# A change to a kernel

A Trainium2 kernel in Tile for eight cores. Each change is traced through the code before it is run; then its result is given, and at the end why.

## The inputs

From the reference program:

~~~python
D_MODEL = 1024
BATCH = 1
SEQ = 1024
DEPTH = 1
CHUNK = 64
D_MIX = D_MODEL
CONV_WIDTH = D_MIX // 2
CONV_GROUPS = 8
CONV_K = 3
HGRN_WIDTH = D_MIX - CONV_WIDTH
HGRN_HEADS = 4
HGRN_DK = HGRN_WIDTH // HGRN_HEADS
HGRN_DV = HGRN_WIDTH // HGRN_HEADS
N_PROJ_SLOTS = 7
PROJ_WIDTH = 3 * CONV_WIDTH + 4 * HGRN_WIDTH
MEM_LEN = 256
XATTN_HEADS = 4
XATTN_HEAD_DIM = D_MODEL // XATTN_HEADS
N_GROUPS = 4
EXPERTS_PER_GROUP = 4
N_EXPERTS = N_GROUPS * EXPERTS_PER_GROUP
TOPK_IN_GROUP = 2
D_EXPERT = D_MODEL // 2
EPS = 1e-6
kernel_name = "hymba_conv_hgrn2_xattn_hiermoe_block"
_drawn_inputs = setup_float32
def setup_float32(seed: int = 0) -> dict:
    key = jax.random.key(0)
    ks = jax.random.split(key, 24)
    f32 = jnp.float32
    def nrm(k, shape, scale):
        return jax.random.normal(k, shape, f32) * scale
    def gain(k, shape):
        return 1.0 + 0.02 * jax.random.normal(k, shape, f32)
    return {
        "x": jax.random.normal(ks[0], (BATCH, SEQ, D_MODEL), f32),
        "mem": jax.random.normal(ks[1], (BATCH, MEM_LEN, D_MODEL), f32),
        "mix_norm": gain(ks[2], (DEPTH, D_MODEL)),
        "w_in": nrm(ks[3], (DEPTH, D_MODEL, PROJ_WIDTH), D_MODEL ** -0.5),
        "conv_w": nrm(ks[4], (DEPTH, CONV_K, CONV_WIDTH), CONV_K ** -0.5),
        "hgrn_lb": jax.random.normal(ks[5], (DEPTH + 1, HGRN_WIDTH), f32),
        "hgrn_norm": gain(ks[6], (DEPTH, HGRN_WIDTH)),
        "w_out": nrm(ks[7], (DEPTH, D_MIX, D_MODEL), D_MIX ** -0.5),
        "xattn_norm": gain(ks[8], (DEPTH, D_MODEL)),
        "mem_norm": gain(ks[9], (DEPTH, D_MODEL)),
        "w_q": nrm(ks[10], (DEPTH, D_MODEL, D_MODEL), D_MODEL ** -0.5),
        "w_kv": nrm(ks[11], (DEPTH, D_MODEL, 2 * D_MODEL), D_MODEL ** -0.5),
        "w_o": nrm(ks[12], (DEPTH, D_MODEL, D_MODEL), D_MODEL ** -0.5),
        "ffn_norm": gain(ks[13], (DEPTH, D_MODEL)),
        "w_group": nrm(ks[14], (DEPTH, D_MODEL, N_GROUPS), D_MODEL ** -0.5),
        "b_group": nrm(ks[15], (DEPTH, N_GROUPS), 0.01),
        "w_expert": nrm(ks[16], (DEPTH, D_MODEL, N_EXPERTS), D_MODEL ** -0.5),
        "b_expert": nrm(ks[17], (DEPTH, N_EXPERTS), 0.01),
        "w_gate": nrm(ks[18], (DEPTH, N_EXPERTS, D_MODEL, D_EXPERT), D_MODEL ** -0.5),
        "w_up": nrm(ks[19], (DEPTH, N_EXPERTS, D_MODEL, D_EXPERT), D_MODEL ** -0.5),
        "w_down": nrm(ks[20], (DEPTH, N_EXPERTS, D_EXPERT, D_MODEL), D_EXPERT ** -0.5),
        "final_norm": gain(ks[21], (D_MODEL,)),
    }
def setup_float32(seed=0):
    import zlib
    import numpy as np
    out = dict(_drawn_inputs(seed))
    spreads = {}
    factors = {'hgrn_norm': 3.512,
     'xattn_norm': 7.599,
     'mem_norm': 8.0,
     'ffn_norm': 2.733,
     'b_group': 64.0,
     'b_expert': 24.082,
     'final_norm': 7.539}
    for name, (base, spread) in spreads.items():
        noise = np.random.default_rng([zlib.crc32(name.encode()), seed]).standard_normal(out[name].shape)
        drawn = base * np.exp(spread * noise) if base else spread * noise
        out[name] = __import__('jax').numpy.asarray(drawn.astype(out[name].dtype))
    for name, factor in factors.items():
        out[name] = (out[name] * factor).astype(out[name].dtype)
    return out
def setup_inputs():
    return {k: jnp.asarray(v).astype(jnp.bfloat16) for k, v in setup_float32(0).items()}
~~~

## The kernel

This version passes the check below.

~~~python
import numpy as np
import concourse.bass as bass
from concourse import mybir
BF = mybir.dt.bfloat16
FH = mybir.dt.float16
F32 = mybir.dt.float32
ALU = mybir.AluOpType
ACT = mybir.ActivationFunctionType
AX = mybir.AxisListType
GROUP = [list(range(8))]
CORES = ("core_a", "core_b", "hbm")
EPS = 1e-6
CAP = 32
TAGS = {
    "t4": "memT0 memT1 h1T EA memin mf0 mf1 h1f hid sil og xs0 xs1 ys0 ys1 x1 x2",
    "t2": "ez uu ff lbt lb oml EDq EDk Xq Xk sg ccs cva wo wq wqT of lbr",
    "t1": "kk kT qT qs vv ks X1 X2 X3 qe ssend yb EL disp wdisp wtmp wdT hnr idf",
    "hx": "h1 h1l h2 h3 h3n cvt mh00 mh01 mh10 mh11 gv vw h2T h3T pe pT yT",
    "xys": "lfh qw",
}
TAG_BUFS = {"t4": 8, "t2": 8, "t1": 10, "hx": 4, "xys": 1}
def input_shard_spec():
    return {
        "x": (None, CORES, None),
        "w_q": (None, "hbm", ("core_a", "core_b")),
        "w_o": (None, ("core_a", "core_b"), "hbm"),
        "w_gate": (None, CORES, None, None),
        "w_up": (None, CORES, None, None),
        "w_down": (None, CORES, None, None),
    }
def _decay_matrices():
    u = np.arange(128)[:, None]
    t = np.arange(128)[None, :]
    mats = []
    for blk in (128, 64, 32):
        base = (t // blk) * blk
        mid = base + blk // 2
        late = t >= mid
        q = late & (u >= mid) & (u <= t)
        k = (~late) & (u > t) & (u < mid)
        mats.append((q | k).astype(np.float16))
    mats.append((u <= t).astype(np.float16))
    m = (t // 16) * 16 + 7
    d = ((u > m) & (u <= t)).astype(np.float16) - ((u > t) & (u <= m)).astype(np.float16)
    mats.append(d)
    mats.append((u > t).astype(np.float16))
    mats.append((u < t).astype(np.float16))
    mats.append(np.eye(128, dtype=np.float16))
    s32 = np.arange(128)[:, None] % 32
    t32 = np.arange(32)[None, :]
    mats.append((s32 <= t32).astype(np.float16))
    return np.concatenate(mats, axis=1)
def _core_table():
    tab = np.zeros((8, 16), np.float32)
    for c in range(8):
        tab[c, :c] = 1.0
        if c:
            tab[c, 8 + c - 1] = 1.0
    return tab
def kernel(tc, ins, outs):
    nc = tc.nc
    out = outs[0]
    pid = nc.partition_id()
    head = nc.snap(pid // 2) if hasattr(nc, "snap") else pid // 2
    consts = nc.inline_tensor(_decay_matrices(), "cmats")
    coretab = nc.inline_tensor(_core_table(), "coretab")
    E = mybir.EngineType
    with tc.tile_pool(name="sb", bufs=1) as sb, tc.tile_pool(name="wp", bufs=7) as wp, tc.tile_pool(
        name="ps", bufs=6, space=bass.MemoryType.PSUM
    ) as psp:
        tags = {}
        for tag, names in TAGS.items():
            for n in names.split():
                tags[n] = tag
        def T(shape, dt, name):
            if name in tags:
                return sb.tile(shape, dt, name=name, tag=tags[name], bufs=TAG_BUFS[tags[name]])
            return sb.tile(shape, dt, name=name)
        def PS(dt=F32):
            return psp.tile([128, 512 if dt == F32 else 1024], dt, name="ps", tag="ps", bufs=6)
        def RES(name):
            return psp.tile([128, 512], F32, name=name, tag="res", bufs=2)
        blall = T([128, 8, 4], F32, "blall")
        Sall = T([128, 8, 512], FH, "Sall")
        uall = T([128, 8, 8], FH, "uall")
        Gall = [T([128, 8, 512], FH, "Gall%d" % i) for i in range(2)]
        VWall = T([128, 8, 1024], FH, "VWall")
        xrecv = [T([128, 8, 256], FH, "xrecv%d" % i) for i in range(2)]
        yrecv = [T([128, 2, 1024], FH, "yrecv%d" % e) for e in range(2)]
        oall = VWall[:].bitcast(BF)
        DEP = mybir.DependencyInfo(mybir.DependencyClass.Sync, mybir.DependencyReason.DATA)
        chain = []
        def big(dst, src, behind=None):
            d = nc.sync.dma_start(out=dst, in_=src)
            if behind is not None:
                tc.add_manual_dep(d.ins, behind.name, DEP, reason="leave the queues to the send")
            if len(chain) >= 3:
                tc.add_manual_dep(d.ins, chain[-3].ins.name, DEP, reason="pace the weight loads")
            chain.append(d)
            return d
        V = nc.vector
        A = nc.scalar
        P = nc.gpsimd
        with tc.manual_schedule(engines={E.PE, E.Activation, E.DVE, E.Pool, E.SP}), tc.collective(
            replica_groups=GROUP,
            shared_outs=[t[:] for t in (blall, Sall, uall, *Gall, VWall, *xrecv, *yrecv)],
            sems=11,
        ) as cc:
            sb_, ss_, su_, sg0, sg1, sv_, sx0, sx1, sy0, sy1, so_ = cc.sems
            def last():
                t = cc.last_trigger
                return t.ins if hasattr(t, "ins") else t
            def bcast(dst, src, sem, pat="R p f -> S p R f", kind="repeat", after=None):
                cc.remote_dma_broadcast_einops(dst, src, remote_sem=sem, **{kind: pat})
                if after is not None:
                    tc.add_manual_dep(last(), after.ins.name, DEP, reason="send behind the weight loads")
                cc.wait_inc(sem, 16, acquire=[dst])
            A.preload_act_table_set("natural_log_exp_and_others")
            xin = T([128, 1024], BF, "xin")
            nc.sync.dma_start(out=xin[:], in_=ins["x"][0])
            rows = {}
            def row(i, n):
                s = ins[n][0:1, :] if len(ins[n].shape) == 2 else ins[n][:].unsqueeze(0)
                rows[i] = sb.tile([128, 1024], BF, name="row%d" % i, tag="row", bufs=3)
                nc.sync.dma_start(out=rows[i][:], in_=s.broadcast_to([128, 1024]))
            row(0, "mix_norm")
            cm = T([128, 8 * 128 + 32], FH, "cm")
            nc.sync.dma_start(out=cm[:], in_=consts[:, :])
            ident = cm[:, 896:1024]
            mask32 = cm[:, 1024:1056]
            win = ins["w_in"][0].rearrange("(k p) c -> p k c", p=128)
            W = {}
            def load_slot(nm, s):
                W[nm] = wp.tile([128, 8, 512], BF, name="w_" + nm, tag="wbig")
                for i in range(2):
                    big(W[nm][:, i * 4 : i * 4 + 4, :], win[:, i * 4 : i * 4 + 4, s * 512 : (s + 1) * 512])
            load_slot("hf", 4)
            lbr = T([128, 2, 512], BF, "lbr")
            for i in range(2):
                nc.sync.dma_start(out=lbr[:, i, :], in_=ins["hgrn_lb"][i : i + 1, :].broadcast_to([128, 512]))
            load_slot("hq", 3)
            load_slot("hi", 5)
            memin = T([128, 2, 1024], BF, "memin")
            big(memin[:], ins["mem"][0].rearrange("(a p) d -> p a d", p=128))
            row(1, "mem_norm")
            wkv = wp.tile([128, 2, 8, 256], BF, name="wkv", tag="wbig")
            kvsrc = ins["w_kv"][0].rearrange("(k p) c -> p k c", p=128)
            big(wkv[:, 0], kvsrc[:, :, bass.ds(head * 256, 256)])
            wq = T([128, 4, 256], BF, "wq")
            big(wq[:], ins["w_q"][0].rearrange("(k p) c -> p k c", p=128))
            load_slot("cc", 1)
            load_slot("cx", 2)
            load_slot("hg", 6)
            hnr = T([128, 512], BF, "hnr")
            nc.sync.dma_start(out=hnr[:], in_=ins["hgrn_norm"][0:1, :].broadcast_to([128, 512]))
            row(2, "xattn_norm")
            cwr = T([12, 128], BF, "cwr")
            nc.sync.dma_start(out=cwr[:], in_=ins["conv_w"][0].rearrange("j (a c) -> (j a) c", c=128))
            load_slot("cb", 0)
            big(wkv[:, 1], kvsrc[:, :, bass.ds(head * 256 + 1024, 256)])
            wo = T([128, 2, 512], BF, "wo")
            big(wo[:], ins["w_o"][0].rearrange("(k p) c -> p k c", p=128))
            wout = [wp.tile([128, 4, 1024], BF, name="wout%d" % i, tag="wbig") for i in range(2)]
            wosrc = ins["w_out"][0].rearrange("(k p) c -> p k c", p=128)
            for i in range(4):
                if i == 3:
                    wlast = chain[-1]
                big(wout[i // 2][:, 2 * (i % 2) : 2 * (i % 2) + 2, :], wosrc[:, 2 * i : 2 * i + 2, :])
            msk = T([128, 16], F32, "msk")
            P.dma_start(out=msk[:], in_=coretab[bass.ds(pid, 1), :].broadcast_to([128, 16]))
            epsb = T([128, 2], F32, "epsb")
            V.memset(epsb[:, 0:1], EPS)
            V.memset(epsb[:, 1:2], 1.0)
            one = epsb[:, 1:2]
            Amat = T([128, 4, 128], FH, "Amat")
            V.memset(Amat[:], 0.0)
            zero = Amat[:].rearrange("p h t -> p (h t)")
            iot = T([128, CAP], F32, "iot")
            P.iota(iot[:], pattern=[[1, CAP]], base=-1000, channel_multiplier=0, allow_small_or_imprecise_dtypes=True)
            ident_bf = T([128, 128], BF, "ident_bf")
            P.tensor_copy(ident_bf[:], ident)
            junk = T([128, 1024], BF, "junk")
            idf = T([128, 128], F32, "idf")
            P.tensor_copy(idf[:], ident)
            MM = nc.tensor.matmul
            def warm(p, n):
                for _ in range(n):
                    MM(p[:], lhsT=zero[:, 0:128], rhs=zero, start=True, stop=True)
            def rstd(src, nm):
                ss = T([128, 1], F32, "ss_" + nm)
                A.activation(junk[:], src, ACT.Square, accum_out=ss[:])
                rs = T([128, 1], F32, "rs_" + nm)
                A.activation(rs[:], ss[:], ACT.Ln, scale=1.0 / 1024, bias=epsb[:, 0:1])
                A.activation(rs[:], rs[:], ACT.Exp, scale=-0.5)
                return ss, rs
            def scaled(src, rs, gi, dst, hh):
                sl = slice(hh * 512, hh * 512 + 512)
                V.scalar_tensor_tensor(dst[:, sl], src[:, sl], rs[:], rows[gi][:, sl], ALU.mult, ALU.mult)
            def tposes(src, n, idn=None, dt=FH):
                pt = PS(dt)
                for k in range(n):
                    nc.tensor.transpose(pt[:, k * 128 : (k + 1) * 128], src(k), ident if idn is None else idn)
                return pt
            def v4(pt, a=0, b=4):
                return pt[:, a * 128 : b * 128].rearrange("p (a b) -> p a b", b=128)
            def evac8(pt, dst, n=8):
                half = n // 2
                A.activation(dst(0, half), v4(pt, 0, half), ACT.Copy)
                V.tensor_copy(dst(half, n), v4(pt, half, n))
            h1f = T([128, 1024], F32, "h1f")
            h1 = T([128, 1024], FH, "h1")
            h1l = T([128, 1024], FH, "h1l")
            h1T = T([128, 2, 8, 128], FH, "h1T")
            pw = PS()
            warm(pw, 9)
            ss1, rs1 = rstd(xin[:], "n1")
            for hh in range(2):
                sl = slice(hh * 512, hh * 512 + 512)
                scaled(xin, rs1, 0, h1f, hh)
                A.activation(h1[:, sl], h1f[:, sl], ACT.Copy)
            for hh in range(2):
                sl = slice(hh * 512, hh * 512 + 512)
                V.tensor_tensor(h1l[:, sl], h1f[:, sl], h1[:, sl], ALU.subtract)
            pt0 = tposes(lambda k: h1[:, k * 128 : (k + 1) * 128], 8)
            pt1 = tposes(lambda k: h1l[:, k * 128 : (k + 1) * 128], 8)
            evac8(pt0, lambda a, b: h1T[:, 0, a:b, :])
            evac8(pt1, lambda a, b: h1T[:, 1, a:b, :])
            rr = T([128, 1], F32, "rr")
            irr = T([128, 2], F32, "irr")
            A.activation(rr[:], ss1[:], ACT.Ln, scale=1.0 / 1024, bias=one)
            A.activation(irr[:, 0:1], rr[:], ACT.Exp, scale=0.5)
            A.activation(rr[:], rr[:], ACT.Exp, scale=-0.5)
            lbt = T([128, 512], F32, "lbt")
            lb = T([128, 512], F32, "lb")
            oml = T([128, 512], F32, "oml")
            V.tensor_tensor(lbt[:], lbr[:, 1, :], lbr[:, 0, :], ALU.subtract)
            V.tensor_scalar(lbt[:], lbt[:], 43.0, None, ALU.min)
            A.activation(lbt[:], lbt[:], ACT.Exp)
            A.activation(lbt[:], lbt[:], ACT.Ln, bias=one)
            A.activation(lb[:], lbt[:], ACT.Exp, scale=-1.0)
            V.tensor_scalar(oml[:], lb[:], -1.0, 1.0, ALU.mult, ALU.add)
            V.tensor_scalar(irr[:, 1:2], irr[:, 0:1], 1.0 / 16, None, ALU.mult)
            def proj(nm, n=2, p=None):
                p = PS() if p is None else p
                for i in range(n):
                    for k in range(8):
                        MM(p[:], lhsT=h1T[:, i, k, :], rhs=W[nm][:, k, :],
                           start=(i == 0 and k == 0), stop=(i == n - 1 and k == 7))
                return p
            zf = proj("hf")
            zq = proj("hq")
            zv = proj("hi", 1)
            ez = T([128, 512], F32, "ez")
            uu = T([128, 512], F32, "uu")
            ff = T([128, 512], F32, "ff")
            V.tensor_scalar(ez[:], zf[:], -43.0, None, ALU.max)
            A.activation(ez[:], ez[:], ACT.Exp, scale=-1.0)
            A.activation(ez[:], ez[:], ACT.Ln, bias=one)
            A.activation(ez[:], ez[:], ACT.Exp, scale=-1.0)
            qs = T([128, 512], FH, "qs")
            V.tensor_copy(qs[:], zq[:])
            V.tensor_tensor(uu[:], oml[:], ez[:], ALU.mult)
            V.tensor_tensor(ff[:], uu[:], lb[:], ALU.add)
            kk = T([128, 512], FH, "kk")
            P.tensor_tensor(kk[:], oml[:], uu[:], ALU.subtract)
            A.activation(ff[:], ff[:], ACT.Ln)
            rsm = [rstd(memin[:, 0, :], "m0")[1]]
            lfh = T([128, 2, 512], FH, "lfh")
            V.tensor_copy(lfh[:, 0, :], ff[:])
            V.tensor_tensor(lfh[:, 1, :], ff[:], lfh[:, 0, :], ALU.subtract)
            vv = T([128, 512], FH, "vv")
            A.activation(vv[:], zv[:], ACT.Copy)
            memT = [T([128, 8, 256], FH, "memT0")]
            mf, mh = [], []
            def mem_scale(a):
                mf.append(T([128, 1024], F32, "mf%d" % a))
                mh.append([T([128, 1024], FH, "mh%d0" % a)])
                for hh in range(2):
                    sl = slice(hh * 512, hh * 512 + 512)
                    scaled(memin[:, a, :], rsm[a], 1, mf[a], hh)
                    A.activation(mh[a][0][:, sl], mf[a][:, sl], ACT.Copy)
            def mem_tpose(a, lo):
                pt = tposes(lambda k: mh[a][lo][:, k * 128 : (k + 1) * 128], 8)
                V.tensor_copy(memT[lo][:, :, a * 128 : a * 128 + 128], v4(pt, 0, 8))
            EA = T([128, 4, 512], FH, "EA")
            blast = T([128, 4], F32, "blast")
            def decay(h):
                pa = PS()
                for i in range(2):
                    MM(pa[:], lhsT=lfh[:, i, h * 128 : h * 128 + 128], rhs=cm[:, 0:512],
                       start=(i == 0), stop=(i == 1))
                V.tensor_copy(blast[:, h : h + 1], pa[:, 511:512])
                A.activation(EA[:, h, :], pa[:], ACT.Exp)
            def projT(nm, p=None):
                p = PS() if p is None else p
                for a in range(4):
                    for k in range(8):
                        MM(p[:, a * 128 : a * 128 + 128], lhsT=W[nm][:, k, a * 128 : a * 128 + 128],
                           rhs=h1T[:, 0, k, :], start=(k == 0), stop=(k == 7))
                return p
            pl = PS()
            for i in range(2):
                MM(pl[:], lhsT=cm[:, 640:768], rhs=lfh[:, i, :], start=(i == 0), stop=(i == 1))
            EL = T([128, 512], FH, "EL")
            A.activation(EL[:], pl[:], ACT.Exp)
            mem_scale(0)
            ks = T([128, 512], FH, "ks")
            V.tensor_tensor(ks[:], kk[:], EL[:], ALU.mult)
            rsm.append(rstd(memin[:, 1, :], "m1")[1])
            ptq = tposes(lambda k: qs[:, k * 128 : (k + 1) * 128], 4)
            ptk = tposes(lambda k: kk[:, k * 128 : (k + 1) * 128], 4)
            qT = T([128, 4, 128], FH, "qT")
            V.tensor_copy(qT[:], v4(ptq))
            kT = T([128, 4, 128], FH, "kT")
            V.tensor_copy(kT[:], v4(ptk))
            pst = PS()
            for h in range(4):
                MM(pst[:, h * 128 : h * 128 + 128], lhsT=ks[:, h * 128 : h * 128 + 128],
                   rhs=vv[:, h * 128 : h * 128 + 128], start=True, stop=True)
            ssend = T([128, 512], FH, "ssend")
            V.tensor_copy(ssend[:], pst[:])
            bcast(Sall[:], ssend[:], ss_)
            mem_tpose(0, 0)
            for h in range(4):
                decay(h)
            bcast(blall[:], blast[:], sb_)
            mem_scale(1)
            pd = PS()
            for h in range(4):
                for i in range(2):
                    MM(pd[:, h * 128 : h * 128 + 128], lhsT=lfh[:, i, h * 128 : h * 128 + 128],
                       rhs=cm[:, 512:640], start=(i == 0), stop=(i == 1))
            EDq = T([128, 512], F32, "EDq")
            EDk = T([128, 512], F32, "EDk")
            A.activation(EDq[:], pd[:], ACT.Exp)
            A.activation(EDk[:], pd[:], ACT.Exp, scale=-1.0)
            wqT = T([128, 2, 4, 128], BF, "wqT")
            ptw = PS(BF)
            for et in range(2):
                for dtile in range(4):
                    i = et * 4 + dtile
                    nc.tensor.transpose(ptw[:, i * 128 : i * 128 + 128], wq[:, dtile, et * 128 : et * 128 + 128], ident_bf[:])
            A.activation(wqT[:].rearrange("p a b c -> p (a b c)"), ptw[:], ACT.Copy)
            mem_tpose(1, 0)
            pcc = projT("cc")
            ccs = T([128, 512], F32, "ccs")
            A.activation(ccs[:], pcc[:], ACT.Copy)
            kvT = T([128, 2, 2, 256], FH, "kvT")
            def kvproj(i):
                p = PS()
                nlo = 1
                for et in range(2):
                    for lo in range(nlo):
                        for k in range(8):
                            MM(p[:, et * 256 : et * 256 + 256], lhsT=wkv[:, i, k, et * 128 : et * 128 + 128],
                               rhs=memT[lo][:, k, :], start=(lo == 0 and k == 0), stop=(lo == nlo - 1 and k == 7))
                hi = kvT[:, i].rearrange("p a b -> p (a b)")
                A.activation(hi, p[:], ACT.Copy)
            X = [T([128, 4, 128], FH, "X%d" % (i + 1)) for i in range(3)]
            for lv, blk in enumerate((128, 64, 32)):
                hb = blk // 2
                e4 = EA[:, :, lv * 128 : lv * 128 + 128].rearrange("p h (b t) -> p h b t", t=blk)
                x4 = X[lv][:].rearrange("p h (b t) -> p h b t", t=blk)
                k4 = kT[:].rearrange("p h (b t) -> p h b t", t=blk)
                q4 = qT[:].rearrange("p h (b t) -> p h b t", t=blk)
                V.tensor_tensor(x4[:, :, :, 0:hb], k4[:, :, :, 0:hb], e4[:, :, :, 0:hb], ALU.mult)
                V.tensor_tensor(x4[:, :, :, hb:blk], q4[:, :, :, hb:blk], e4[:, :, :, hb:blk], ALU.mult)
            Xq = T([128, 4, 128], F32, "Xq")
            Xk = T([128, 4, 128], F32, "Xk")
            P.tensor_tensor(Xk[:], kT[:], EDk[:].rearrange("p (h t) -> p h t", h=4), ALU.mult)
            V.tensor_tensor(Xq[:], qT[:], EDq[:].rearrange("p (h t) -> p h t", h=4), ALU.mult)
            qe = T([128, 4, 128], FH, "qe")
            V.tensor_tensor(qe[:], qT[:], EA[:, :, 384:512], ALU.mult)
            wj = T([128, 8, 4], F32, "wj")
            bm = T([128, 8, 4], F32, "bm")
            wjh = T([128, 5, 4], FH, "wjh")
            mskb = msk[:, 0:8].unsqueeze(2).to_broadcast([128, 8, 4])
            P.tensor_tensor(bm[:], blall[:], mskb, ALU.mult)
            P.memset(wj[:], 0.0)
            for j in range(5, -1, -1):
                P.tensor_tensor(wj[:, j, :], wj[:, j + 1, :], bm[:, j + 1, :], ALU.add)
            A.activation(wj[:], wj[:], ACT.Exp)
            P.tensor_tensor(wj[:], wj[:], mskb, ALU.mult)
            P.tensor_copy(wjh[:], wj[:, 0:5, :])
            kvproj(0)
            p1 = PS()
            for h in range(4):
                MM(p1[0:64, h * 64 : h * 64 + 64], lhsT=X[0][:, h, 0:64], rhs=X[0][:, h, 64:128],
                   start=True, stop=True)
            A.activation(Amat[0:64, :, 64:128], p1[0:64, 0:256].rearrange("p (h t) -> p h t", h=4), ACT.Copy)
            p2 = PS()
            for h in range(4):
                for b in range(2):
                    o = b * 64
                    MM(p2[o : o + 32, h * 32 : h * 32 + 32], lhsT=X[1][:, h, o : o + 32],
                       rhs=X[1][:, h, o + 32 : o + 64], start=True, stop=True)
            for o in (0, 64):
                A.activation(Amat[o : o + 32, :, o + 32 : o + 64],
                             p2[o : o + 32, 0:128].rearrange("p (h t) -> p h t", h=4), ACT.Copy)
            p3 = PS()
            for h in range(4):
                for b in range(4):
                    o = b * 32
                    MM(p3[o : o + 32, h * 32 : h * 32 + 32], lhsT=Xk[:, h, o : o + 32],
                       rhs=Xq[:, h, o : o + 32], start=True, stop=True)
                    MM(p3[o : o + 16, h * 32 + 16 : h * 32 + 32], lhsT=X[2][:, h, o : o + 16],
                       rhs=X[2][:, h, o + 16 : o + 32], start=True, stop=True)
            for b in range(4):
                o = b * 32
                V.tensor_tensor(
                    Amat[o : o + 32, :, o : o + 32],
                    p3[o : o + 32, 0:128].rearrange("p (h t) -> p h t", h=4),
                    mask32[o : o + 32, :].unsqueeze(1).to_broadcast([32, 4, 32]), ALU.mult)
            pcx = projT("cx")
            uT = T([128, 4, 130], F32, "uT")
            P.memset(uT[:, :, 0:2], 0.0)
            V.tensor_tensor(uT[:, :, 2:130], ccs[:].rearrange("p (a t) -> p a t", a=4),
                            pcx[:].rearrange("p (a t) -> p a t", a=4), ALU.mult)
            uh = T([128, 8], FH, "uh")
            V.tensor_copy(uh[:].rearrange("p (a t) -> p a t", a=4), uT[:, :, 128:130])
            bcast(uall[:], uh[:], su_)
            pcw = PS(BF)
            nc.tensor.transpose(pcw[:, 0:12], cwr[:], ident_bf[0:12, 0:12])
            cw = T([128, 12], F32, "cw")
            V.tensor_copy(cw[:], pcw[:, 0:12])
            cva = T([128, 4, 128], F32, "cva")
            cvt = T([128, 4, 128], F32, "cvt")
            P.tensor_tensor(cva[:], uT[:, :, 0:128], cw[:, 0:4].unsqueeze(2).to_broadcast([128, 4, 128]), ALU.mult)
            for j in (1, 2):
                P.tensor_tensor(cvt[:], uT[:, :, j : j + 128],
                                cw[:, 4 * j : 4 * j + 4].unsqueeze(2).to_broadcast([128, 4, 128]), ALU.mult)
                P.tensor_tensor(cva[:], cva[:], cvt[:], ALU.add)
            qw = T([128, 7, 4, 128], FH, "qw")
            for j in range(5):
                V.tensor_tensor(qw[:, j], qe[:], wjh[:, j, :].unsqueeze(2).to_broadcast([128, 4, 128]), ALU.mult)
            for j in (5, 6):
                for h in range(4):
                    A.activation(qw[:, j, h, :], qe[:, h, :], ACT.Copy, scale=wj[:, j, h : h + 1])
            gv = T([128, 1024], FH, "gv")
            for g in range(2):
                p = PS()
                for i in range(2):
                    dtile = g * 2 + i
                    for j in range(2):
                        et = j % 2
                        MM(p[:, i * 256 : i * 256 + 256], lhsT=wqT[:, et, dtile, :],
                           rhs=kvT[:, 0, et, :], start=(j == 0), stop=(j == 1))
                if g:
                    V.tensor_copy(gv[:, g * 512 : g * 512 + 512], p[:])
                else:
                    A.activation(gv[:, g * 512 : g * 512 + 512], p[:], ACT.Copy)
            for g in range(2):
                bcast(Gall[g][:], gv[:, g * 512 : g * 512 + 512], (sg0, sg1)[g], after=wlast if g == 0 else None)
            zg = proj("hg", 1, RES("zg"))
            sg = T([128, 512], F32, "sg")
            V.tensor_scalar(sg[:], zg[:], -43.0, None, ALU.max)
            A.activation(sg[:], sg[:], ACT.Exp, scale=-1.0)
            A.activation(sg[:], sg[:], ACT.Ln, bias=one)
            A.activation(sg[:], sg[:], ACT.Exp, scale=-1.0)
            V.tensor_tensor(sg[:], sg[:], hnr[:], ALU.mult)
            V.tensor_tensor(sg[:], zg[:], sg[:], ALU.mult)
            po = PS()
            for h in range(4):
                hs = slice(h * 128, h * 128 + 128)
                MM(po[:, hs], lhsT=Amat[:, h, :], rhs=vv[:, hs], start=True, stop=False)
                for j in range(7):
                    MM(po[:, hs], lhsT=qw[:, j, h, :], rhs=Sall[:, j, hs], start=False, stop=(j == 6))
            oss = T([128, 4], F32, "oss")
            ors = T([128, 4], F32, "ors")
            yb = T([128, 512], FH, "yb")
            for h in range(4):
                hs = slice(h * 128, h * 128 + 128)
                A.activation(junk[:, hs], po[:, hs], ACT.Square, accum_out=oss[:, h : h + 1])
            A.activation(ors[:], oss[:], ACT.Ln, scale=1.0 / 128, bias=epsb[:, 0:1])
            A.activation(ors[:], ors[:], ACT.Exp, scale=-0.5)
            pcb = projT("cb", RES("pcb"))
            utmp = T([128, 8, 8], F32, "utmp")
            V.tensor_tensor(utmp[:], uall[:], msk[:, 8:16].unsqueeze(2).to_broadcast([128, 8, 8]), ALU.mult)
            usel = T([128, 8], F32, "usel")
            V.tensor_reduce(usel[:], utmp[:].rearrange("p j c -> p c j"), AX.X, ALU.add)
            hal = T([128, 2, 8], F32, "hal")
            u2 = usel[:].rearrange("p (a t) -> p a t", a=4)
            V.tensor_tensor(hal[:, 0, :].rearrange("p (a t) -> p a t", a=4), u2,
                            cw[:, 0:4].unsqueeze(2).to_broadcast([128, 4, 2]), ALU.mult)
            V.tensor_tensor(hal[:, 1, 0:4].unsqueeze(2), u2[:, :, 1:2], cw[:, 4:8].unsqueeze(2), ALU.mult)
            V.tensor_tensor(cva[:, :, 0:2], cva[:, :, 0:2], hal[:, 0, :].rearrange("p (a t) -> p a t", a=4), ALU.add)
            V.tensor_tensor(cva[:, :, 0:1], cva[:, :, 0:1], hal[:, 1, 0:4].unsqueeze(2), ALU.add)
            yT = T([128, 8, 128], FH, "yT")
            V.tensor_tensor(yT[:, 0:4, :], cva[:], pcb[:].rearrange("p (a t) -> p a t", a=4), ALU.mult)
            for h in range(4):
                hs = slice(h * 128, h * 128 + 128)
                V.scalar_tensor_tensor(yb[:, hs], po[:, hs], ors[:, h : h + 1], sg[:, hs], ALU.mult, ALU.mult)
            kvproj(1)
            vw = T([128, 1024], FH, "vw")
            for mt in range(2):
                p = PS()
                for et in range(2):
                    MM(p[:], lhsT=kvT[:, 1, et, mt * 128 : mt * 128 + 128], rhs=wo[:, et, :],
                       start=(et == 0), stop=(et == 1))
                if mt:
                    V.tensor_copy(vw[:, mt * 512 : mt * 512 + 512], p[:])
                else:
                    A.activation(vw[:, mt * 512 : mt * 512 + 512], p[:], ACT.Copy)
            bcast(VWall[:], vw[:], sv_)
            vtrig = last()
            row(3, "ffn_norm")
            bias = T([128, 20], BF, "bias")
            nc.sync.dma_start(out=bias[:, 0:4], in_=ins["b_group"][0:1, :].broadcast_to([128, 4]))
            nc.sync.dma_start(out=bias[:, 4:20], in_=ins["b_expert"][0:1, :].broadcast_to([128, 16]))
            wr = T([128, 8, 20], BF, "wr")
            nc.sync.dma_start(out=wr[:, :, 0:4], in_=ins["w_group"][0].rearrange("(k p) c -> p k c", p=128))
            nc.sync.dma_start(out=wr[:, :, 4:20], in_=ins["w_expert"][0].rearrange("(k p) c -> p k c", p=128))
            wg, wu, wd = [], [], []
            nload = len(chain)
            for e in range(2):
                wg.append(wp.tile([128, 8, 512], BF, name="wg%d" % e, tag="wbig"))
                wu.append(wp.tile([128, 8, 512], BF, name="wu%d" % e, tag="wbig"))
                wd.append(wp.tile([128, 4, 1024], BF, name="wd%d" % e, tag="wbig"))
                for t, n, p in ((wg, "w_gate", 8), (wu, "w_up", 8), (wd, "w_down", 4)):
                    s = ins[n][0, e].rearrange("(k p) f -> p k f", p=128)
                    for i in range(2):
                        sl = slice(i * p // 2, (i + 1) * p // 2)
                        big(t[e][:, sl], s[:, sl], vtrig if len(chain) < nload + 1 else None)
            row(4, "final_norm")
            xr2 = [RES("xres%d" % n) for n in range(2)]
            for n in range(2):
                MM(xr2[n][:], lhsT=ident_bf[:], rhs=xin[:, n * 512 : n * 512 + 512], start=True, stop=False)
                for k in range(4):
                    MM(xr2[n][:], lhsT=yT[:, k, :], rhs=wout[0][:, k, n * 512 : n * 512 + 512], start=False, stop=False)
            pty = tposes(lambda k: yb[:, k * 128 : (k + 1) * 128], 4)
            evac8(pty, lambda a, b: yT[:, 4 + a : 4 + b, :], n=4)
            for n in range(2):
                for k in range(4):
                    MM(xr2[n][:], lhsT=yT[:, 4 + k, :], rhs=wout[1][:, k, n * 512 : n * 512 + 512], start=False, stop=(k == 3))
            def stats(nm):
                ss = T([128, 2], F32, "ss_" + nm)
                b0 = T([128, 1], F32, "b0_" + nm)
                rs = T([128, 1], F32, "rs_" + nm)
                for n in range(2):
                    A.activation(junk[:, n * 512 : n * 512 + 512], xr2[n][:], ACT.Square, accum_out=ss[:, n : n + 1])
                V.tensor_scalar(b0[:], ss[:, 0:1], 1.0 / 1024, EPS, ALU.mult, ALU.add)
                A.activation(rs[:], ss[:, 1:2], ACT.Ln, scale=1.0 / 1024, bias=b0[:, 0:1])
                A.activation(rs[:], rs[:], ACT.Exp, scale=-0.5)
                return rs
            def keep(nm):
                t = T([128, 1024], F32, nm)
                for n in range(2):
                    A.activation(t[:, n * 512 : n * 512 + 512], xr2[n][:], ACT.Copy)
                return t
            def restart(t):
                for n in range(2):
                    MM(xr2[n][:], lhsT=idf[:], rhs=t[:, n * 512 : n * 512 + 512], start=True, stop=False)
            def gained(gi, dst):
                for n in range(2):
                    sl = slice(n * 512, n * 512 + 512)
                    V.scalar_tensor_tensor(dst[:, sl], xr2[n][:], rr[:], rows[gi][:, sl], ALU.mult, ALU.mult)
            def tpose_halves(src, dst):
                for n in range(2):
                    pt = tposes(lambda k: src[:, (4 * n + k) * 128 : (4 * n + k + 1) * 128], 4)
                    evac8(pt, lambda a, b: dst[:, 4 * n + a : 4 * n + b, :], n=4)
            h2 = T([128, 1024], FH, "h2")
            gained(2, h2)
            ps_s = [PS() for g in range(2)]
            warm(ps_s[0], 4)
            rs2 = stats("n2")
            h2T = T([128, 8, 128], FH, "h2T")
            tpose_halves(h2, h2T)
            x1 = keep("x1")
            sc = T([128, 1], F32, "sc")
            nsc = T([128, 1], F32, "nsc")
            V.tensor_tensor(sc[:], rs2[:], irr[:, 1:2], ALU.mult)
            V.tensor_scalar(nsc[:], sc[:], -1.0, None, ALU.mult)
            mx = T([128, 4], F32, "mx")
            sm = T([128, 4], F32, "sm")
            rsm4 = T([128, 4], F32, "rsm4")
            pe = T([128, 4, 256], FH, "pe")
            pT = T([128, 8, 128], FH, "pT")
            Gv = [t[:].rearrange("p (h f) c -> p h f c", f=2) for t in Gall]
            VWv = VWall[:].rearrange("p (h f) c -> p h f c", f=2)
            for dh in range(2):
                for g in range(2):
                    for f in range(2):
                        for dd in range(2):
                            MM(ps_s[g][:], lhsT=h2T[:, f * 4 + 2 * dh + dd, :],
                               rhs=Gv[dh][:, 2 * g : 2 * g + 2, f, dd * 256 : dd * 256 + 256],
                               start=(dh == 0 and f == 0 and dd == 0), stop=(dh == 1 and f == 1 and dd == 1))
            restart(x1)
            for g in range(2):
                gs2 = slice(2 * g, 2 * g + 2)
                V.tensor_reduce(mx[:, gs2], ps_s[g][:].rearrange("p (h m) -> p h m", h=2), AX.X, ALU.max)
                V.tensor_scalar(mx[:, gs2], mx[:, gs2], nsc[:, 0:1], None, ALU.mult)
            for h in range(4):
                A.activation(pe[:, h, :], ps_s[h // 2][:, (h % 2) * 256 : (h % 2) * 256 + 256], ACT.Exp, scale=sc[:, 0:1],
                             bias=mx[:, h : h + 1], accum_out=sm[:, h : h + 1])
                V.reciprocal(rsm4[:, h : h + 1], sm[:, h : h + 1])
                V.tensor_scalar(pe[:, h, :], pe[:, h, :], rsm4[:, h : h + 1], None, ALU.mult)
            for g in range(2):
                pt = tposes(lambda k: pe[:, 2 * g + k // 2, (k % 2) * 128 : (k % 2) * 128 + 128], 4)
                evac8(pt, lambda a, b: pT[:, 4 * g + a : 4 * g + b, :], n=4)
                for f in range(2):
                    for hm in range(4):
                        MM(xr2[f][:], lhsT=pT[:, 4 * g + hm, :],
                           rhs=VWv[:, 2 * g + hm // 2, f, (hm % 2) * 512 : (hm % 2) * 512 + 512],
                           start=False, stop=(g == 1 and hm == 3))
            h3 = T([128, 1024], FH, "h3")
            gained(3, h3)
            pw3 = PS()
            warm(pw3, 3)
            rs3 = stats("n3")
            h3T = T([128, 8, 128], FH, "h3T")
            tpose_halves(h3, h3T)
            x2 = keep("x2")
            rs3n = T([128, 1], F32, "rs3n")
            V.tensor_tensor(rs3n[:], rs3[:], irr[:, 0:1], ALU.mult)
            pr = PS()
            for k in range(8):
                MM(pr[:, 0:20], lhsT=h3T[:, k, :], rhs=wr[:, k, :], start=(k == 0), stop=(k == 7))
            h3n = T([128, 1024], FH, "h3n")
            A.activation(h3n[:], h3[:], ACT.Copy, scale=rs3n[:, 0:1])
            lg = T([128, 20], F32, "lg")
            V.scalar_tensor_tensor(lg[:], pr[:, 0:20], rs3n[:, 0:1], bias[:], ALU.mult, ALU.add)
            pw4 = PS()
            warm(pw4, 6)
            gm = T([128, 2], F32, "gm")
            V.tensor_reduce(gm[:, 0:1], lg[:, 0:4], AX.X, ALU.max)
            oneh = T([128, 4], F32, "oneh")
            V.tensor_scalar(oneh[:], lg[:, 0:4], gm[:, 0:1], -1e30, ALU.is_lt, ALU.mult)
            em = T([128, 16], F32, "em")
            V.tensor_tensor(em[:].rearrange("p (g e) -> p g e", g=4), lg[:, 4:20].rearrange("p (g e) -> p g e", g=4),
                            oneh[:].unsqueeze(2).to_broadcast([128, 4, 4]), ALU.add)
            m8 = T([128, 8], F32, "m8")
            V.max(m8[:], em[:])
            sel = T([128, 16], FH, "sel")
            V.tensor_scalar(sel[:], em[:], m8[:, 1:2], None, ALU.is_ge)
            ppos = PS()
            MM(ppos[:, 0:16], lhsT=cm[:, 768:896], rhs=sel[:], start=True, stop=True)
            V.tensor_scalar(gm[:, 1:2], gm[:, 0:1], -1.0, None, ALU.mult)
            nm8 = T([128, 1], F32, "nm8")
            V.tensor_scalar(nm8[:], m8[:, 0:1], -1.0, None, ALU.mult)
            ge = T([128, 4], F32, "ge")
            gs = T([128, 4], F32, "gs")
            ex = T([128, 16], F32, "ex")
            A.activation(ge[:], lg[:, 0:4], ACT.Exp, bias=gm[:, 1:2], accum_out=gs[:, 0:1])
            A.activation(ex[:], em[:], ACT.Exp, bias=nm8[:])
            pos = T([128, 16], F32, "pos")
            V.scalar_tensor_tensor(pos[:], sel[:], -1000.0, ppos[:, 0:16], ALU.mult, ALU.add)
            disp = T([128, 16, CAP], FH, "disp")
            V.tensor_tensor(disp[:], pos[:].unsqueeze(2).to_broadcast([128, 16, CAP]),
                            iot[:].unsqueeze(1).to_broadcast([128, 16, CAP]), ALU.is_equal)
            for kh in range(2):
                xs = T([128, 8, 256], FH, "xs%d" % kh)
                xsv = xs[:].rearrange("p s (k c) -> p s k c", k=4)
                for k in range(4):
                    p = PS()
                    kk_ = kh * 4 + k
                    MM(p[:], lhsT=h3n[:, kk_ * 128 : kk_ * 128 + 128], rhs=disp[:].rearrange("p e c -> p (e c)"),
                       start=True, stop=True)
                    pv = p[:].rearrange("p (s c) -> p s c", s=8)
                    if k % 2:
                        V.tensor_copy(xsv[:, :, k, :], pv)
                    else:
                        A.activation(xsv[:, :, k, :], pv, ACT.Copy)
                bcast(xrecv[kh][:], xs[:], (sx0, sx1)[kh], "R p S f -> S p R f", "rearrange")
            A.preload_act_table_set("silu_and_others")
            V.tensor_tensor(ex[:], ex[:], sel[:], ALU.mult)
            V.tensor_reduce(gs[:, 1:2], ex[:], AX.X, ALU.add)
            V.tensor_tensor(gs[:, 2:3], gs[:, 0:1], gs[:, 1:2], ALU.mult)
            V.reciprocal(gs[:, 3:4], gs[:, 2:3])
            w16 = T([128, 16], F32, "w16")
            V.tensor_scalar(w16[:], ex[:], gs[:, 3:4], None, ALU.mult)
            wdisp = T([128, 16, CAP], FH, "wdisp")
            V.tensor_tensor(wdisp[:], disp[:], w16[:].unsqueeze(2).to_broadcast([128, 16, CAP]), ALU.mult)
            wdT = T([128, 4, 128], FH, "wdT")
            wdv = wdisp[:].rearrange("p (r e) (h c) -> p e h r c", e=2, h=2)
            wtmp = T([128, 4, 128], FH, "wtmp")
            for i in range(4):
                V.tensor_copy(wtmp[:, i, :].rearrange("p (r c) -> p r c", r=8), wdv[:, i // 2, i % 2])
            pt = tposes(lambda k: wtmp[:, k, :], 4)
            evac8(pt, lambda a, b: wdT[:, a:b, :], n=4)
            pw5 = PS()
            warm(pw5, 10)
            xr = [t[:].rearrange("p r (k e c) -> p r k e c", k=4, e=2) for t in xrecv]
            hid = T([128, 2, 4, 256], FH, "hid")
            sil = T([128, 2, 512], F32, "sil")
            for e in range(2):
                ys = T([128, 2, 1024], FH, "ys%d" % e)
                for fp in range(2):
                    pg = PS()
                    pu = PS()
                    for dst, wt in ((pg, wg), (pu, wu)):
                        for f2 in range(2):
                            f = fp * 2 + f2
                            for k in range(8):
                                MM(dst[:, f2 * 256 : f2 * 256 + 256].rearrange("p (h r c) -> p h r c", h=2, r=8),
                                   lhsT=wt[e][:, k, f * 128 : f * 128 + 128],
                                   rhs=xr[k // 4][:, :, k % 4, e, :].rearrange("p r (h c) -> p h r c", h=2), start=(k == 0), stop=(k == 7))
                    A.activation(sil[:, fp, :], pg[:], ACT.Silu)
                    V.tensor_tensor(hid[:, e, 2 * fp : 2 * fp + 2, :].rearrange("p a b -> p (a b)"),
                                    sil[:, fp, :], pu[:], ALU.mult)
                for ch in range(2):
                    for n in range(2):
                        p = PS()
                        for f in range(4):
                            MM(p[:], lhsT=hid[:, e, f, ch * 128 : ch * 128 + 128], rhs=wd[e][:, f, n * 512 : n * 512 + 512],
                               start=(f == 0), stop=(f == 3))
                        if n:
                            V.tensor_copy(ys[:, ch, n * 512 : n * 512 + 512], p[:])
                        else:
                            A.activation(ys[:, ch, n * 512 : n * 512 + 512], p[:], ACT.Copy)
                if e:
                    A.preload_act_table_set("natural_log_exp_and_others")
                bcast(yrecv[e][:], ys[:], (sy0, sy1)[e], "R (S a) f d -> S (R a) f d", "rearrange")
            restart(x2)
            pw6 = PS()
            for e in range(2):
                for n in range(2):
                    for i in range(2):
                        MM(xr2[n][:], lhsT=wdT[:, 2 * e + i, :], rhs=yrecv[e][:, i, n * 512 : n * 512 + 512],
                           start=False, stop=(e == 1 and i == 1))
                if e == 0:
                    warm(pw6, 6)
            og = T([128, 1024], F32, "og")
            for n in range(2):
                sl = slice(n * 512, n * 512 + 512)
                V.tensor_tensor(og[:, sl], xr2[n][:], rows[4][:, sl], ALU.mult)
            rs4 = stats("n4")
            of = T([128, 1024], BF, "of")
            V.tensor_scalar(of[:, 0:512], og[:, 0:512], rs4[:], None, ALU.mult)
            A.activation(of[:, 512:1024], og[:, 512:1024], ACT.Copy, scale=rs4[:, 0:1])
            bcast(oall, of[:], so_)
        nc.sync.dma_start(out=out[0].rearrange("(r p) d -> p r d", p=128), in_=oall)
~~~

## The check

Each version is built for the chip and then run in the instruction-level simulator with its race detector on. The run must end, and the outputs must be finite and agree with the reference within bounds. A version can fail by a data race, a semaphore race, a deadlock, NaN or inf, wrong values, a read of memory that it has not written, or a refusal by the build. The simulator fills memory that was never written with NaN and refuses most reads of bytes that still belong to an earlier tile. Tile gives a tile its slot at its first write; tiles of one tag take their slots in the order in which the code first writes them, while other ready work may be reordered; a deadlock over slots is found when the kernel is built. The race detector takes semaphore waits and drains, with what follows from them, as order. Queue order serves between TensorE's matmuls and transposes, except in the row-tile case below; on another engine it does not order a compute instruction's write after an earlier compute instruction's read, whatever the distance. It also counts as data races, when nothing orders them, two engines on one PSUM bank and 32-partition quadrant, reads included; two matmuls from different row tiles of one tiling mode into one bank and quadrant; and two Pool instructions in which different Q7 cores both read or both write the same 16 partitions, the cores being counted from each operand's start partition. A wait on an engine's compute instruction covers its earlier compute instructions. Most reads of SBUF or PSUM bytes last written under another tensor's name are refused, padding included.

## Change 1, to the kernel above

~~~diff
--- before.py
+++ after.py
@@ -14,8 +14,8 @@
 TAGS = {
     "t4": "memT0 memT1 h1T EA memin mf0 mf1 h1f hid sil og xs0 xs1 ys0 ys1 x1 x2",
     "t2": "ez uu ff lbt lb oml EDq EDk Xq Xk sg ccs cva wo wq wqT of lbr",
-    "t1": "kk kT qT qs vv ks X1 X2 X3 qe ssend yb EL disp wdisp wtmp wdT hnr idf",
-    "hx": "h1 h1l h2 h3 h3n cvt mh00 mh01 mh10 mh11 gv vw h2T h3T pe pT yT",
+    "t1": "kk kT qT qs vv ks X1 X2 X3 qe ssend yb EL silr disp wdisp wtmp wdT hnr idf",
+    "hx": "h1 h1l h2 h3 h3n cvt hidr mh00 mh01 mh10 mh11 gv vw h2T h3T pe pT yT",
     "xys": "lfh qw",
 }
 TAG_BUFS = {"t4": 8, "t2": 8, "t1": 10, "hx": 4, "xys": 1}
@@ -82,6 +82,7 @@
             return psp.tile([128, 512], F32, name=name, tag="res", bufs=2)
         blall = T([128, 8, 4], F32, "blall")
         Sall = T([128, 8, 512], FH, "Sall")
+        cnall = T([128, 8, 2], F32, "cnall")
         uall = T([128, 8, 8], FH, "uall")
         Gall = [T([128, 8, 512], FH, "Gall%d" % i) for i in range(2)]
         VWall = T([128, 8, 1024], FH, "VWall")
@@ -103,10 +104,10 @@
         P = nc.gpsimd
         with tc.manual_schedule(engines={E.PE, E.Activation, E.DVE, E.Pool, E.SP}), tc.collective(
             replica_groups=GROUP,
-            shared_outs=[t[:] for t in (blall, Sall, uall, *Gall, VWall, *xrecv, *yrecv)],
-            sems=11,
+            shared_outs=[t[:] for t in (blall, Sall, uall, *Gall, VWall, cnall, *xrecv, *yrecv)],
+            sems=18,
         ) as cc:
-            sb_, ss_, su_, sg0, sg1, sv_, sx0, sx1, sy0, sy1, so_ = cc.sems
+            sb_, ss_, su_, sg0, sg1, sv_, sx0, sx1, sy0, sy1, so_, sn_, *sf_ = cc.sems
             def last():
                 t = cc.last_trigger
                 return t.ins if hasattr(t, "ins") else t
@@ -180,6 +181,8 @@
             ident_bf = T([128, 128], BF, "ident_bf")
             P.tensor_copy(ident_bf[:], ident)
             junk = T([128, 1024], BF, "junk")
+            ones = T([128, 128], FH, "ones")
+            P.memset(ones[:], 1.0)
             idf = T([128, 128], F32, "idf")
             P.tensor_copy(idf[:], ident)
             MM = nc.tensor.matmul
@@ -634,6 +637,8 @@
             V.tensor_scalar(sel[:], em[:], m8[:, 1:2], None, ALU.is_ge)
             ppos = PS()
             MM(ppos[:, 0:16], lhsT=cm[:, 768:896], rhs=sel[:], start=True, stop=True)
+            pcn = PS()
+            MM(pcn[:, 0:16], lhsT=ones[:], rhs=sel[:], start=True, stop=True)
             V.tensor_scalar(gm[:, 1:2], gm[:, 0:1], -1.0, None, ALU.mult)
             nm8 = T([128, 1], F32, "nm8")
             V.tensor_scalar(nm8[:], m8[:, 0:1], -1.0, None, ALU.mult)
@@ -662,6 +667,10 @@
                         A.activation(xsv[:, :, k, :], pv, ACT.Copy)
                 bcast(xrecv[kh][:], xs[:], (sx0, sx1)[kh], "R p S f -> S p R f", "rearrange")
             A.preload_act_table_set("silu_and_others")
+            cnt = T([128, 2], F32, "cnt")
+            V.tensor_reduce(cnt[:, 0:1], pcn[:, 0:16], AX.X, ALU.max)
+            V.tensor_copy(cnt[:, 1:2], cnt[:, 0:1])
+            bcast(cnall[:], cnt[:], sn_)
             V.tensor_tensor(ex[:], ex[:], sel[:], ALU.mult)
             V.tensor_reduce(gs[:, 1:2], ex[:], AX.X, ALU.add)
             V.tensor_tensor(gs[:, 2:3], gs[:, 0:1], gs[:, 1:2], ALU.mult)
@@ -710,6 +719,74 @@
                 if e:
                     A.preload_act_table_set("natural_log_exp_and_others")
                 bcast(yrecv[e][:], ys[:], (sy0, sy1)[e], "R (S a) f d -> S (R a) f d", "rearrange")
+            cmx = T([128, 1], F32, "cmx")
+            V.tensor_reduce(cmx[:], cnall[:].rearrange("p r c -> p (r c)"), AX.X, ALU.max)
+            cmi = T([128, 1], mybir.dt.int32, "cmi")
+            V.tensor_copy(cmi[:], cmx[:])
+            nmax = nc.values_load(cmi[0:1, 0:1], min_val=0, max_val=128)
+            pr_ = T([128, 16], F32, "posr")
+            d_ = T([128, 16, CAP], FH, "disp")
+            wd_ = T([128, 16, CAP], FH, "wdisp")
+            wt_ = T([128, 4, 128], FH, "wtmp")
+            wdT_ = T([128, 4, 128], FH, "wdT")
+            xy_ = T([128, 4096], FH, "qw")
+            x_ = xy_[:].rearrange("p (s f) -> p s f", s=8)
+            y_ = xy_[:].rearrange("p (f d) -> p f d", f=4)
+            hd_ = T([128, 4, 256], FH, "hidr")
+            sl_ = T([128, 256], F32, "silr")
+            def extra_round(r):
+                A.preload_act_table_set("silu_and_others")
+                V.tensor_scalar(pr_[:], pos[:], float(-CAP * r), None, ALU.add)
+                V.tensor_tensor(d_[:], pr_[:].unsqueeze(2).to_broadcast([128, 16, CAP]),
+                                iot[:].unsqueeze(1).to_broadcast([128, 16, CAP]), ALU.is_equal)
+                V.tensor_tensor(wd_[:], d_[:], w16[:].unsqueeze(2).to_broadcast([128, 16, CAP]), ALU.mult)
+                xf = Gall[0]
+                yf = (Gall[1], Sall)[r % 2]
+                xv = x_.rearrange("p s (k c) -> p s k c", k=8)
+                for k in range(8):
+                    p = PS()
+                    MM(p[:], lhsT=h3n[:, k * 128 : k * 128 + 128], rhs=d_[:].rearrange("p e c -> p (e c)"),
+                       start=True, stop=True)
+                    V.tensor_copy(xv[:, :, k, :], p[:].rearrange("p (s c) -> p s c", s=8))
+                bcast(xf[:], x_, sf_[2 * r - 2], "R p S f -> S p R f", "rearrange")
+                wv_ = wd_[:].rearrange("p (r e) (h c) -> p e h r c", e=2, h=2)
+                for i in range(4):
+                    V.tensor_copy(wt_[:, i, :].rearrange("p (r c) -> p r c", r=8), wv_[:, i // 2, i % 2])
+                evac8(tposes(lambda k: wt_[:, k, :], 4), lambda a, b: wdT_[:, a:b, :], n=4)
+                xr_ = xf[:].rearrange("p r (k e c) -> p r k e c", k=8, e=2)
+                for e in range(2):
+                    for f in range(4):
+                        pg = PS()
+                        pu = PS()
+                        for dst, wt in ((pg, wg), (pu, wu)):
+                            for k in range(8):
+                                MM(dst[:, 0:256].rearrange("p (h r c) -> p h r c", h=2, r=8),
+                                   lhsT=wt[e][:, k, f * 128 : f * 128 + 128],
+                                   rhs=xr_[:, :, k, e, :].rearrange("p r (h c) -> p h r c", h=2), start=(k == 0), stop=(k == 7))
+                        A.activation(sl_[:], pg[:, 0:256], ACT.Silu)
+                        V.tensor_tensor(hd_[:, f, :], sl_[:], pu[:, 0:256], ALU.mult)
+                    for ch in range(2):
+                        for n in range(2):
+                            p = PS()
+                            for f in range(4):
+                                MM(p[:], lhsT=hd_[:, f, ch * 128 : ch * 128 + 128], rhs=wd[e][:, f, n * 512 : n * 512 + 512],
+                                   start=(f == 0), stop=(f == 3))
+                            V.tensor_copy(y_[:, 2 * e + ch, n * 512 : n * 512 + 512], p[:])
+                yv = yf[:].rearrange("p a b -> p (a b)").rearrange("p (f d) -> p f d", f=4)
+                bcast(yv, y_, sf_[2 * r - 1], "R (S a) f d -> S (R a) f d", "rearrange")
+                for n in range(2):
+                    sl = slice(n * 512, n * 512 + 512)
+                    p = PS()
+                    for i in range(4):
+                        MM(p[:], lhsT=wdT_[:, i, :], rhs=yv[:, i, sl], start=(i == 0), stop=(i == 3))
+                    V.tensor_tensor(x2[:, sl], x2[:, sl], p[:], ALU.add)
+                A.preload_act_table_set("natural_log_exp_and_others")
+            def rounds(r):
+                if r * CAP < 128:
+                    with tc.If(nmax > r * CAP):
+                        extra_round(r)
+                        rounds(r + 1)
+            rounds(1)
             restart(x2)
             pw6 = PS()
             for e in range(2):
~~~

### Trace

1. The hunks in order.
- `TAGS`: `silr` joins t1 (10 slots), `hidr` joins hx (4 slots).
- `cnall` [128,8,2] F32 is a new receive buffer.
- `shared_outs` gains `cnall`. `sems` goes from 11 to 18, and the unpack gains `sn_, *sf_`.
- `ones` [128,128] FH is written by Pool `memset`.
- `pcn`, a "ps" bank, is written by a matmul of `ones` and `sel`.
- `cnt` [128,2] is reduced from `pcn[:, 0:16]` and broadcast on `sn_`.
- After the expert loop: `cmx`, `cmi`, `nmax`, ten handles, `extra_round`, `rounds(1)`. It touches tags t1, hx and xys, receive buffers `Gall` and `Sall`, and `x2`.

2. Semaphores and trips. The unpack takes 11 old names and `sn_`, leaving 18-12 = 6 in `sf_`. `rounds(1)`: 32<128, indices 0 and 1. `rounds(2)`: 64<128, indices 2 and 3. `rounds(3)`: 96<128, indices 4 and 5. `rounds(4)`: 128<128 is false. Each `sf_` entry serves one broadcast and one `wait_inc(sem, 16, ...)`, so no second stream can fill a wait. Skipped rounds skip both the send and the wait. All cores must branch alike: `cmx` is the maximum over the eight received pairs, the same values everywhere. That closes it.

3. Space, since xys grows. The new tile named "qw" has 4096 FH = 8192 B; the old had 7·4·128·2 = 7168.
- Tags: t4 32768, t2 16384, t1 10240, hx 8192, xys 8192: 75776.
- wbig 7·8192 = 57344 and row 3·2048 = 6144: 139264.
- Receive buffers: blall 128, Sall 8192, uall 128, Gall 16384, VWall 16384, xrecv 8192, yrecv 8192, cnall 64: 57664, giving 196928.
- xin 2048, cm 2112, cwr 256, msk 64, epsb 32, Amat 1024, iot 128, ident_bf 256, junk 2048, kvT 2048, uT 2080, wr 320: 12416, giving 209344.
- Old small tiles, padded to 32 B, about 2240; new ones: ones 256, cnt, cmx, cmi 96, posr 64. Total about 212000.
The Trainium skill's SBUF page leaves about 208 KiB = 212992 B after the descriptor scratch. It fits by about 1 KiB, narrow but inside. `silr` is 1024 B (t1 slot 1024) and `hidr` 2048 B (hx slot 2048), so neither tag grows.

4. `pcn` is first written before the eight dispatch tiles and read only after them by `V.tensor_reduce(cnt[:, 0:1], pcn[:, 0:16], ...)`. Could the sixth later "ps" tile need its slot while DVE is held behind that tile's copy? That would need a fixed rotation. The base contradicts rotation: `idf` in t1 is written at the start and last read by `restart(x2)`, while far more than ten t1 tiles are written between. Slots come from those that are free. Five "ps" banks remain for the dispatch tiles, each evacuated at once by ScalarE or DVE. No cycle.

5. `pcn` values. `ones` is all 1.0 with K = 128, so every partition holds the per-expert count, at most 128, exact in fp32. DVE may read PSUM; `cnt` goes to SBUF. Both `cnt` columns are written before the send. The pattern "R p f -> S p R f" gives [128,8,2], the shape of `cnall`, and fills it. `cmi` is int32 from a whole number, inside `max_val=128`.

6. Slots for the late tiles. t1: `idf` and `wdT` are live, and disp, wdisp, wtmp, wdT, silr make seven of ten. hx: only `h3n` must live; `hidr` takes another slot. xys has one slot: old `qw` was last read by the `po` matmuls, long done, so the new tile can take it. t4: x2, xs0, xs1, hid, sil, ys0, ys1 and og make eight of eight. wp: `wd1` is the last wbig tile written, so longer life of the expert weights blocks nothing. No slot cycle.

7. Index arithmetic of a round. `iot` runs -1000..-969. A selected token has `pos` = idx-1000; round 1 subtracts 32, so idx 32..63 match; round 3 matches 96..127. An unselected token is at least -96 and never matches. `x_` is [128,8,512] with 512 = 8 k × 64, and 64 = 2 experts × 32, as `xr_` splits it. Each gate matmul writes 2·8·16 = 256 columns in (h r c) order. `hd_[:, f, ch*128:...]` picks one h with (r c) on 128 output partitions. `y_[:, 2*e+ch]` matches `wt_[:, i]` with i//2 = e and i%2 = h. "(S a)" has a = 16. `yv[:, i]` pairs with `wdT_[:, i]`. The gated result is added to `x2`, which `restart(x2)` reads afterwards. Rounds partition the indices, so nothing is counted twice.

8. `x_` and `y_` are views of one tile. Could `V.tensor_copy(y_...)` overwrite x before the send has read it? Each core's send is a tracked reader of `x_`, and the y copies write the same tile, so Tile sets the wait; additionally y depends on `xf` data that has arrived. Round 2's `xv` copies overwrite `y_` under the same rule. Names also agree: readers of `xy_` see bytes written under `xy_`.

9. Remote writes into old receive buffers. `Gall[0]` and `Gall[1]` are read by the score matmuls, `Sall` by the `po` matmuls. Can a fast core write while a slow one still reads? The fast core's DVE runs `V.tensor_reduce(cmx[:], cnall...)` before the `xv` copies, and it needs every core's `cnt`. Each `cnt` depends on `sel`, hence on h3, hence on softmax over those scores; a wait on PE covers its earlier `po` reads. So all old reads are ordered before the first remote write.

10. Reuse between rounds. Round 2 writes `Gall[0]` again. The sender's DVE has done round 1's `x2` add, which waited on matmuls that waited for y from all cores; each core's y follows its reads of `Gall[0]`. y alternates Sall, Gall[1], Sall. Round 3's write to `Sall` follows receipt of round 2's data from all cores, and each core's round 2 x copies follow its round 1 `x2` adds. `x2` is complete from `keep("x2")`. This closes.

11. Activation tables and engines. `silu_and_others` is set at the round's start and `natural_log_exp_and_others` at its end, so the set before `stats("n4")` is the same whether the branch is taken or not. GpSimd's only new compute operand is SBUF `ones`. New DVE inputs take one PSUM tensor at most. Each new matmul group starts with `start` and writes its own bank; the two 16-column or 256-column uses never share a bank. Legal.

12. Branch lowering. `tc.If` blocks are scheduled as units and the nesting is plain. How the collective treats a send inside an `If` is not printed; nothing visible forbids it. `nmax` comes from SBUF written by DVE, with waits supplied by Tile.

13. Forecast: no failing access follows from the lines. The riskiest new access is the remote write to `Gall[0]`, closed by the `cmx` reduction waiting for all of `cnall`. Remaining doubts are the 1 KiB space margin and sends inside conditional blocks. A pass is expected.

Verdict before the run: it passes the check (chance of passing: 70 in 100).

### Result

The version passed the check.

## Why change 1 passed

A near version deadlocked:

~~~text
concourse.bass_interp.DeadlockException: Deadlock detected!
Tile disp_1346 (needed by I-1342, BassTileConditionalBlock from kernel.py::785) is waiting for a slot of tag 't1' of pool 'sb' (bufs=10); only 2 of that tag's slots are held (by idf_210, wdT_1099), but this control-flow block can't start until as many are free as its body uses.
If the tiles on a line above must be live at the same time, raise bufs= for their tag or give some of them another tag.
Core 0, ins I-2188, InstMatmult from kernel.py::555 deadlocked waiting for instruction I-2180, InstTensorTensor from kernel.py::781 to complete in instruction I-2188
[cut]
~~~

From that version to this one (the hunks that bear on the fault; one other is left out):

~~~diff
--- before.py
+++ after.py
@@ -725,17 +725,23 @@
             V.tensor_copy(cmi[:], cmx[:])
             nmax = nc.values_load(cmi[0:1, 0:1], min_val=0, max_val=128)
+            pr_ = T([128, 16], F32, "posr")
+            d_ = T([128, 16, CAP], FH, "disp")
+            wd_ = T([128, 16, CAP], FH, "wdisp")
+            wt_ = T([128, 4, 128], FH, "wtmp")
+            wdT_ = T([128, 4, 128], FH, "wdT")
+            xy_ = T([128, 4096], FH, "qw")
+            x_ = xy_[:].rearrange("p (s f) -> p s f", s=8)
+            y_ = xy_[:].rearrange("p (f d) -> p f d", f=4)
+            hd_ = T([128, 4, 256], FH, "hidr")
+            sl_ = T([128, 256], F32, "silr")
             def extra_round(r):
                 A.preload_act_table_set("silu_and_others")
-                pr_ = T([128, 16], F32, "posr")
                 V.tensor_scalar(pr_[:], pos[:], float(-CAP * r), None, ALU.add)
-                d_ = T([128, 16, CAP], FH, "disp")
                 V.tensor_tensor(d_[:], pr_[:].unsqueeze(2).to_broadcast([128, 16, CAP]),
                                 iot[:].unsqueeze(1).to_broadcast([128, 16, CAP]), ALU.is_equal)
-                wd_ = T([128, 16, CAP], FH, "wdisp")
                 V.tensor_tensor(wd_[:], d_[:], w16[:].unsqueeze(2).to_broadcast([128, 16, CAP]), ALU.mult)
                 xf = Gall[0]
                 yf = (Gall[1], Sall)[r % 2]
-                x_ = T([128, 8, 512], FH, "qw")
-                xv = x_[:].rearrange("p s (k c) -> p s k c", k=8)
+                xv = x_.rearrange("p s (k c) -> p s k c", k=8)
                 for k in range(8):
                     p = PS()
@@ -743,15 +749,11 @@
                        start=True, stop=True)
                     V.tensor_copy(xv[:, :, k, :], p[:].rearrange("p (s c) -> p s c", s=8))
-                bcast(xf[:], x_[:], sf_[2 * r - 2], "R p S f -> S p R f", "rearrange")
-                wt_ = T([128, 4, 128], FH, "wtmp")
+                bcast(xf[:], x_, sf_[2 * r - 2], "R p S f -> S p R f", "rearrange")
                 wv_ = wd_[:].rearrange("p (r e) (h c) -> p e h r c", e=2, h=2)
                 for i in range(4):
                     V.tensor_copy(wt_[:, i, :].rearrange("p (r c) -> p r c", r=8), wv_[:, i // 2, i % 2])
-                wdT_ = T([128, 4, 128], FH, "wdT")
                 evac8(tposes(lambda k: wt_[:, k, :], 4), lambda a, b: wdT_[:, a:b, :], n=4)
                 xr_ = xf[:].rearrange("p r (k e c) -> p r k e c", k=8, e=2)
-                y_ = T([128, 4, 1024], FH, "qw")
                 for e in range(2):
-                    hd_ = T([128, 4, 256], FH, "hidr")
                     for f in range(4):
                         pg = PS()
@@ -762,5 +764,4 @@
                                    lhsT=wt[e][:, k, f * 128 : f * 128 + 128],
                                    rhs=xr_[:, :, k, e, :].rearrange("p r (h c) -> p h r c", h=2), start=(k == 0), stop=(k == 7))
-                        sl_ = T([128, 256], F32, "silr")
                         A.activation(sl_[:], pg[:, 0:256], ACT.Silu)
                         V.tensor_tensor(hd_[:, f, :], sl_[:], pu[:, 0:256], ALU.mult)
~~~

The riskiest place is the slots of tag `t1` at `with tc.If(nmax > r * CAP):`. The near version's message gives the rule: a control-flow block "can't start until as many are free as its body uses". Two of the ten `t1` slots were held (`idf_210`, `wdT_1099`), so eight were free.

There, `T(...)` ran inside `extra_round`. One round made `disp`, `wdisp`, `wtmp` and `wdT` once each and `silr` at each of 2·4 trips of the `e` and `f` loops: twelve `t1` tiles. That exceeds eight even before `rounds(r + 1)`, which nests the later rounds in the same body. The two held tiles cannot leave first: `idf` is read by `restart(x2)` and the older `wdT` by the final combine, both after the block.

In this version `d_`, `wd_`, `wt_`, `wdT_` and `sl_` are made once, before `rounds(1)`. All three rounds rewrite the same five tiles, and five fit in eight. `hd_` likewise becomes one `hx` tile, and `xy_` is the single `xys` tile, viewed as `x_` and `y_`.

The near version's wait of `I-2188` on `I-2180` is likely a consequence; the message does not tie it to the slots. The deadlock was found in the build, so no program reached a chip.

The trace in hindsight. The forecast was right. Step 6 decided it: its count, two live tiles plus five new ones, "seven of ten", agrees with the holders in the message. It did not state that a block needs its slots free before it starts, and step 12 passed over the nesting; hence the cause was only partly reached.

Step 2 is false in "Skipped rounds skip both the send and the wait": `wait_inc` only declares a count, and the join pads a skipped arm up to the largest total.

The byte total in step 3 recounts to 212000 against about 208 KiB, and the build accepted it. Steps 8 and 12 rested partly on unseen builder behaviour for sends inside an `If`; the pass settles that for the build, while whether any round executed is not shown.

To carry over. When tiles are used inside a runtime `If` and other tiles of their tag, not used in it, stay live past the block, count for that tag every tile its body first writes, loop trips and nested blocks included, against the slots left by the live tiles. Handles made once before the block and rewritten in each round keep that count small.
